# Dilated-attention q and k transposes moved from TensorE and PSUM to ScalarE 16-bit planes and DMA transposes

A Trainium2 kernel in raw Bass, reviewed for correctness before it was run.

## The reference

~~~python
import jax, jax.numpy as jnp
from jax import lax
import numpy as np
D_MODEL = 2048
BATCH = 1
SEQ = 256
DEPTH = 1
N_HEADS_MLA = 8
Q_LORA = 512
KV_LORA = 256
MLA_NOPE = 128
MLA_ROPE = 64
MLA_V = 128
MLA_QK = MLA_NOPE + MLA_ROPE
DIL_GROUPS = ((128, 1), (512, 4), (2048, 16))
N_DIL_GROUPS = len(DIL_GROUPS)
N_HEADS_DIL = 8
DIL_HEAD = 128
DIL_ROT = DIL_HEAD // 4
ROPE_THETA = 500000.0
D_FF = 5632
PLE_DIM = 256
EPS = 1e-6
Q_BLOCK = 128
NEG = -1e30
OFF_CQ = 0
OFF_CKV = OFF_CQ + Q_LORA
OFF_KR = OFF_CKV + KV_LORA
OFF_DIL = OFF_KR + MLA_ROPE
DIL_QKV = N_DIL_GROUPS * 3 * N_HEADS_DIL * DIL_HEAD
OFF_GATE = OFF_DIL + DIL_QKV
N_BRANCH = 2
D_IN = OFF_GATE + N_BRANCH * D_MODEL
kernel_name = "hybrid_mla_dilated_gated_macaron"
def rmsnorm(x, g):
    xf = x.astype(jnp.float32)
    y = xf * lax.rsqrt(jnp.mean(xf * xf, axis=-1, keepdims=True) + EPS)
    return (y * g.astype(jnp.float32)).astype(x.dtype)
def rope(x, pos):
    rd = x.shape[-1]
    half = rd // 2
    inv = ROPE_THETA ** (-jnp.arange(half, dtype=jnp.float32) * 2.0 / rd)
    ang = pos.astype(jnp.float32)[..., None] * inv
    cos = jnp.cos(ang)[:, :, None, :]
    sin = jnp.sin(ang)[:, :, None, :]
    xf = x.astype(jnp.float32)
    x1, x2 = xf[..., :half], xf[..., half:]
    return jnp.concatenate([x1 * cos - x2 * sin, x2 * cos + x1 * sin], axis=-1).astype(x.dtype)
def swiglu(h, wg, wu, wd):
    return (jax.nn.silu(h @ wg) * (h @ wu)) @ wd
def causal_block_attention(q, k, v):
    B, S, H, Dq = q.shape
    nq = S // Q_BLOCK
    qb = q.reshape(B, nq, Q_BLOCK, H, Dq).transpose(1, 0, 2, 3, 4)
    starts = jnp.arange(nq, dtype=jnp.int32) * Q_BLOCK
    kpos = jnp.arange(S, dtype=jnp.int32)
    def one_block(args):
        qi, s0 = args
        sc = jnp.einsum('bqhd,bkhd->bhqk', qi, k).astype(jnp.float32)
        qpos = s0 + jnp.arange(Q_BLOCK, dtype=jnp.int32)
        mask = kpos[None, :] <= qpos[:, None]
        pr = jax.nn.softmax(jnp.where(mask[None, None], sc, NEG), axis=-1)
        return jnp.einsum('bhqk,bkhd->bqhd', pr.astype(v.dtype), v)
    out = lax.map(one_block, (qb, starts))
    return out.transpose(1, 0, 2, 3, 4).reshape(B, S, H, v.shape[-1])
def dilated_window_attention(q, k, v, dil, n):
    B, S, H, Dh = q.shape
    L = S // dil
    Lp = -(-L // n) * n
    nb = Lp // n
    def phase_major(t):
        t = t.reshape(B, L, dil, H, Dh).transpose(0, 2, 1, 3, 4)
        return jnp.pad(t, ((0, 0), (0, 0), (0, Lp - L), (0, 0), (0, 0)))
    def windows(t):
        t = jnp.pad(phase_major(t), ((0, 0), (0, 0), (n, 0), (0, 0), (0, 0)))
        t = t.reshape(B, dil, nb + 1, n, H, Dh)
        return jnp.concatenate([t[:, :, :-1], t[:, :, 1:]], axis=3)
    qb = phase_major(q).reshape(B, dil, nb, n, H, Dh)
    kw = windows(k)
    vw = windows(v)
    sc = jnp.einsum('brnqhc,brnkhc->brnhqk', qb, kw).astype(jnp.float32)
    i = jnp.arange(n)[:, None]
    j = jnp.arange(2 * n)[None, :]
    dist = i + n - j
    band = (dist >= 0) & (dist <= n)
    keyok = ((jnp.arange(nb)[:, None] - 1) * n + jnp.arange(2 * n)[None, :]) >= 0
    valid = (band[None] & keyok[:, None, :])[None, None, :, None]
    m = jnp.max(jnp.where(valid, sc, NEG), axis=-1)
    e = jnp.where(valid, jnp.exp(sc - m[..., None]), 0.0)
    l = jnp.sum(e, axis=-1)
    o = jnp.einsum('brnhqk,brnkhc->brnqhc', (e / l[..., None]).astype(v.dtype), vw)
    o = o.reshape(B, dil, Lp, H, Dh)[:, :, :L].transpose(0, 2, 1, 3, 4).reshape(B, S, H, Dh)
    def back(s):
        s = s.transpose(0, 1, 2, 4, 3).reshape(B, dil, Lp, H)[:, :, :L]
        return s.transpose(0, 2, 1, 3).reshape(B, S, H)
    return o, back(m), back(l)
def setup_inputs(seed: int = 0) -> dict:
    key = jax.random.key(seed)
    ks = jax.random.split(key, 32)
    f32 = jnp.float32
    def nrm(k, shape, fan):
        return jax.random.normal(k, shape, f32) * fan ** -0.5
    def gain(k, shape):
        return 1.0 + 0.1 * jax.random.normal(k, shape, f32)
    Dp = DEPTH
    return {
        "x": jax.random.normal(ks[0], (BATCH, SEQ, D_MODEL), f32),
        "p": jax.random.normal(ks[1], (DEPTH, BATCH, SEQ, PLE_DIM), f32),
        "positions": jnp.arange(SEQ, dtype=jnp.int32)[None, :]
        + jax.random.randint(ks[2], (BATCH, 1), 0, 4096, dtype=jnp.int32),
        "g_ffn1": gain(ks[3], (Dp, D_MODEL)),
        "w1_gate": nrm(ks[4], (Dp, D_MODEL, D_FF), D_MODEL),
        "w1_up": nrm(ks[5], (Dp, D_MODEL, D_FF), D_MODEL),
        "w1_down": nrm(ks[6], (Dp, D_FF, D_MODEL), D_FF),
        "g_mix": gain(ks[7], (Dp, D_MODEL)),
        "w_in": nrm(ks[8], (Dp, D_MODEL, D_IN), D_MODEL),
        "g_cq": gain(ks[9], (Dp, Q_LORA)),
        "w_uq": nrm(ks[10], (Dp, Q_LORA, N_HEADS_MLA * MLA_QK), Q_LORA),
        "g_ckv": gain(ks[11], (Dp, KV_LORA)),
        "w_ukv": nrm(ks[12], (Dp, KV_LORA, N_HEADS_MLA * (MLA_NOPE + MLA_V)), KV_LORA),
        "g_q_mla": gain(ks[13], (Dp, MLA_QK)),
        "g_k_mla": gain(ks[14], (Dp, MLA_QK)),
        "g_q_dil": gain(ks[15], (Dp, N_DIL_GROUPS, DIL_HEAD)),
        "g_k_dil": gain(ks[16], (Dp, N_DIL_GROUPS, DIL_HEAD)),
        "w_br_mla": nrm(ks[17], (Dp, N_HEADS_MLA * MLA_V, D_MODEL), N_HEADS_MLA * MLA_V),
        "w_br_dil": nrm(ks[18], (Dp, N_HEADS_DIL * DIL_HEAD, D_MODEL), N_HEADS_DIL * DIL_HEAD),
        "w_o": nrm(ks[19], (Dp, D_MODEL, D_MODEL), D_MODEL),
        "g_ffn2": gain(ks[20], (Dp, D_MODEL)),
        "w2_gate": nrm(ks[21], (Dp, D_MODEL, D_FF), D_MODEL),
        "w2_up": nrm(ks[22], (Dp, D_MODEL, D_FF), D_MODEL),
        "w2_down": nrm(ks[23], (Dp, D_FF, D_MODEL), D_FF),
        "g_ple": gain(ks[24], (Dp, D_MODEL)),
        "w_ple_gate": nrm(ks[25], (Dp, D_MODEL, D_MODEL), D_MODEL),
        "w_ple_proj": nrm(ks[26], (Dp, PLE_DIM, D_MODEL), PLE_DIM),
    }
def reference(x, p, positions, g_ffn1, w1_gate, w1_up, w1_down, g_mix, w_in, g_cq, w_uq,
              g_ckv, w_ukv, g_q_mla, g_k_mla, g_q_dil, g_k_dil, w_br_mla, w_br_dil, w_o,
              g_ffn2, w2_gate, w2_up, w2_down, g_ple, w_ple_gate, w_ple_proj):
    B, S, _ = x.shape
    scale_mla = MLA_QK ** -0.5
    scale_dil = DIL_HEAD ** -0.5
    for i in range(DEPTH):
        x = x + 0.5 * swiglu(rmsnorm(x, g_ffn1[i]), w1_gate[i], w1_up[i], w1_down[i])
        h = rmsnorm(x, g_mix[i])
        proj = h @ w_in[i]
        cq = rmsnorm(proj[..., OFF_CQ:OFF_CKV], g_cq[i])
        q = (cq @ w_uq[i]).reshape(B, S, N_HEADS_MLA, MLA_QK)
        ckv = rmsnorm(proj[..., OFF_CKV:OFF_KR], g_ckv[i])
        kv = (ckv @ w_ukv[i]).reshape(B, S, N_HEADS_MLA, MLA_NOPE + MLA_V)
        k_nope, v = kv[..., :MLA_NOPE], kv[..., MLA_NOPE:]
        k_rope = jnp.broadcast_to(proj[:, :, None, OFF_KR:OFF_DIL], (B, S, N_HEADS_MLA, MLA_ROPE))
        k = jnp.concatenate([k_nope, k_rope], axis=-1)
        q = rmsnorm(q, g_q_mla[i])
        k = rmsnorm(k, g_k_mla[i])
        q = jnp.concatenate([q[..., :MLA_NOPE], rope(q[..., MLA_NOPE:], positions)], axis=-1) * scale_mla
        k = jnp.concatenate([k[..., :MLA_NOPE], rope(k[..., MLA_NOPE:], positions)], axis=-1)
        o_mla = causal_block_attention(q, k, v).reshape(B, S, N_HEADS_MLA * MLA_V)
        dqkv = proj[..., OFF_DIL:OFF_GATE].reshape(B, S, N_DIL_GROUPS, 3, N_HEADS_DIL, DIL_HEAD)
        outs, ms, ls = [], [], []
        for g, (win, dil) in enumerate(DIL_GROUPS):
            qg = rmsnorm(dqkv[:, :, g, 0], g_q_dil[i, g])
            kg = rmsnorm(dqkv[:, :, g, 1], g_k_dil[i, g])
            vg = dqkv[:, :, g, 2]
            qg = jnp.concatenate([rope(qg[..., :DIL_ROT], positions), qg[..., DIL_ROT:]], axis=-1) * scale_dil
            kg = jnp.concatenate([rope(kg[..., :DIL_ROT], positions), kg[..., DIL_ROT:]], axis=-1)
            o, m, l = dilated_window_attention(qg, kg, vg, dil, win // dil)
            outs.append(o)
            ms.append(m)
            ls.append(l)
        m_all = jnp.stack(ms, axis=0)
        l_all = jnp.stack(ls, axis=0)
        wgt = l_all * jnp.exp(m_all - jnp.max(m_all, axis=0, keepdims=True))
        wgt = wgt / jnp.sum(wgt, axis=0, keepdims=True)
        o_dil = jnp.einsum('gbsh,gbshc->bshc', wgt.astype(x.dtype), jnp.stack(outs, axis=0))
        o_dil = o_dil.reshape(B, S, N_HEADS_DIL * DIL_HEAD)
        gates = jax.nn.sigmoid(proj[..., OFF_GATE:].reshape(B, S, N_BRANCH, D_MODEL))
        merged = gates[:, :, 0] * (o_mla @ w_br_mla[i]) + gates[:, :, 1] * (o_dil @ w_br_dil[i])
        x = x + merged @ w_o[i]
        x = x + 0.5 * swiglu(rmsnorm(x, g_ffn2[i]), w2_gate[i], w2_up[i], w2_down[i])
        ple_gate = jax.nn.sigmoid(rmsnorm(x, g_ple[i]) @ w_ple_gate[i])
        x = x + ple_gate * (p[i] @ w_ple_proj[i])
    return x
_drawn_inputs = setup_inputs
def setup_inputs(seed=0):
    import zlib
    import numpy as np
    out = dict(_drawn_inputs(seed))
    spreads = {}
    factors = {'g_cq': 6.361,
     'g_ckv': 4.235,
     'g_q_mla': 6.081,
     'g_k_mla': 6.695,
     'g_q_dil': 6.84,
     'g_k_dil': 7.211,
     'g_ple': 37.093,
     'g_ffn2': 3.411}
    for name, (base, spread) in spreads.items():
        noise = np.random.default_rng([zlib.crc32(name.encode()), seed]).standard_normal(out[name].shape)
        drawn = base * np.exp(spread * noise) if base else spread * noise
        out[name] = __import__('jax').numpy.asarray(drawn.astype(out[name].dtype))
    for name, factor in factors.items():
        out[name] = (out[name] * factor).astype(out[name].dtype)
    return out
~~~

## The kernel before

This version passed the check below.

Parts that the change does not touch are left out, as marked.

~~~python
from contextlib import ExitStack
import concourse.bass as bass
from concourse import mybir
ALU = mybir.AluOpType
ACT = mybir.ActivationFunctionType
AX_X = mybir.AxisListType.X
F32 = mybir.dt.float32
F32R = mybir.dt.float32r
BF16 = mybir.dt.bfloat16
I32 = mybir.dt.int32
U16 = mybir.dt.uint16
ds = bass.ds
P = 128
BANK = 512
SLOTS = 4
UNIT = 1024
EPS = 1e-6
PRIMED = 1
WARM = 6
ROUND = 1.5 * 2.0 ** 23
TWO_PI_1 = 6.28125
TWO_PI_2 = 0.0019340515136718750
TWO_PI_3 = 6.283185307179586 - TWO_PI_1 - TWO_PI_2
PI_DOWN = 3.1415925
class Chain:
    def __init__(self, eng, sem):
        self.eng, self.sem, self.n, self.past = eng, sem, 0, 0
    def __call__(self, ins):
        ins.then_inc(self.sem, 1)
        self.n += 1
        self.eng.wait_ge(self.sem, self.past + self.n)
    def enter(self, i, steps):
        self.past, self.first, self.steps = i * steps, self.n, steps
# ... lines 34 to 36 left out
def hybrid_layer(nc, out, x, p, positions, g_ffn1, w1_gate, w1_up, w1_down, g_mix, w_in, g_cq, w_uq,
# ... lines 38 to 40 left out
    _, S, D = x.shape
    FF = w1_gate.shape[2]
    PLE = p.shape[3]
    LQ, LKV = g_cq.shape[1], g_ckv.shape[1]
    QK = g_q_mla.shape[1]
    GROUPS, HD = g_q_dil.shape[1:]
    NOPE = HD
    ROPE = QK - NOPE
    H = w_br_dil.shape[1] // HD
    ROT = HD // 4
    LAT = LQ + LKV + ROPE
    OFF_GATE = LAT + GROUPS * 3 * H * HD
    NF = inverse_frequencies.shape[1]
    T, KD, KF = S // P, D // P, FF // P
    HQ, HK = H * QK // 2, H * (NOPE + HD) // 2
    assert T == 2 and D == 2 * UNIT and H * HD == UNIT and NF == ROPE // 2 + ROT // 2
    SCALE_MLA, SCALE_DIL = QK ** -0.5, HD ** -0.5
    NG = LQ // P + LKV // P
    FFN_TURNS, FFN_BODY = FF // BANK, 2 * KD // 2
    MERGE_TURNS, MERGE_BODY = D // BANK, 2 * (KD // 2 + H // 2)
# ... lines 61 to 65 left out
    UNITS = sum(counts)
    DOWN_ORDER = (0, 1, 2, 11, 3, 4, 16, 5, 17, 6, 18, 7, 19, 8, 20, 9, 21, 10, 12, 13, 14, 15)
    DOWN_PAIRS = (11, 16, 17, 18, 19, 20, 21)
    LAST_FAST = 2 * DOWN_ORDER.index(DOWN_PAIRS[-1])
    EARLY_CHUNKS = 8
    assert sorted(DOWN_ORDER) == list(range(KF // 2))
    assert all(n % SLOTS == 0 for n in counts)
    with ExitStack() as ctx:
        def sem(name):
            return ctx.enter_context(nc.semaphore(name))
        def sb(name, shape, dt=F32):
            return ctx.enter_context(nc.sbuf_tensor(name, shape, dt))
        ps = ctx.enter_context(nc.psum_tensor("ps", [P, 8, BANK], F32))
        flat = ps[:, :, :].rearrange("p b c -> p (b c)")
        def banks(b, width):
            return flat[:, b * BANK:b * BANK + width]
        ident = sb("ident", [P, P])
# ... lines 83 to 90 left out
        KB = 1024
# ... lines 92 to 111 left out
        FH, FL = at("FH", 0, [P, 4, 3, P], F32R), at("FL", 6 * KB, [P, 4, 3, P], F32R)
        sums, ends = at("sums", 12 * KB, [P, 4, BANK]), at("ends", 20 * KB, [P, 4, BANK])
        TH, TL = at("TH", 28 * KB, [P, 4, BANK], F32R), at("TL", 36 * KB, [P, 4, BANK], F32R)
# ... lines 115 to 127 left out
        junk = at("junk", 88 * KB, [P, UNIT])
        grow_1, grow_rest = at("grow_1", 16 * KB, [KD, P]), at("grow_rest", 17 * KB, [3 * KD + NG + 2, P])
        angle, turns, freq = (at(n, 96 * KB + 256 * j, [P, NF]) for j, n in enumerate(("angle", "turns", "freq")))
        pos_i, pos_f = at("pos_i", 96 * KB + 768, [P, T], I32), at("pos_f", 96 * KB + 800, [P, T])
        q_tok, kv_tok = at("q_tok", 0, [P, T, H * QK]), at("kv_tok", 16 * KB, [P, T, H * (NOPE + HD)])
        cTh, cTl = at("cTh", 32 * KB, [P, NG, S], F32R), at("cTl", 38 * KB, [P, NG, S], F32R)
        nT = at("nT", 32 * KB, [P, H, 2, S])
        rh = at("rh", 48 * KB, [P, T, 2, H, ROPE])
        rT = at("rT", 56 * KB, [P, 2, H // 2, S])
        sq = at("sq", 56 * KB, [P, H * QK])
        tmpA, tmpB = at("tmpA", 62 * KB, [P, H, ROPE // 2]), at("tmpB", 63 * KB, [P, H, ROPE // 2])
        k_rot = at("k_rot", 96 * KB, [P, T, ROPE])
        c_tok = at("c_tok", 88 * KB, [P, T, LAT])
        prob_m, pT_m = at("prob_m", 88 * KB, [P, 2, 2 * P]), at("pT_m", 90 * KB, [P, 2 * P])
        om = at("om", 0, [P, H, 2, S], F32R)
        omh, oml = om[:, :, 0, :], om[:, :, 1, :]
        qT, kT = at("qT", 16 * KB, [P, H, GROUPS, S]), at("kT", 40 * KB, [P, H, GROUPS, S])
        vd = at("vd", 64 * KB, [P, GROUPS, T * UNIT])
        tok = at("tok", 88 * KB, [P, T, UNIT])
        ropeA, ropeB = (at(n, 96 * KB + 512 * j, [P, H, ROT // 2]) for j, n in enumerate(("ropeA", "ropeB")))
        prob_d, pT_d = at("prob_d", 88 * KB, [P, 2, 6 * P]), at("pT_d", 94 * KB, [P, 6 * P])
        sg_first = at("sg_first", 97 * KB, [P, T, BANK])
        od = at("od", 16 * KB, [P, H, 2, S], F32R)
        odh, odl = od[:, :, 0, :], od[:, :, 1, :]
        mTh, mTl = at("mTh", 48 * KB, [P, KD, S], F32R), at("mTl", 64 * KB, [P, KD, S], F32R)
        am = at("am", 80 * KB, [P, T, BANK])
        ends_m = at("ends_m", 84 * KB, [P, 4, BANK])
        TH_m, TL_m = at("TH_m", 32 * KB, [P, 4, BANK], F32R), at("TL_m", 40 * KB, [P, 4, BANK], F32R)
        sums_m = at("sums_m", 40 * KB, [P, 4, BANK])
        whole_m, forms_m = at("whole_m", 32 * KB, [P, 3, 2, S]), at("forms_m", 40 * KB, [P, 4, 3, P])
        FH_m = at("FH_m", 96 * KB, [P, 4, 3, P], F32R)
        FL_m = [at(f"FL_m{a}", where * KB, [P, 2, 3, P], F32R) for a, where in enumerate((60, 76))]
        sgp = at("sgp", 0, [P, T, UNIT])
        p_tok = at("p_tok", 16 * KB, [P, T, PLE])
        pTh, pTl = at("pTh", 18 * KB, [P, PLE // P, S], F32R), at("pTl", 20 * KB, [P, PLE // P, S], F32R)
        raw_in = [sem(f"raw_in{j}") for j in range(SLOTS)]
        hi_ready, lo_ready = sem("hi_ready"), sem("lo_ready")
        unit_done = sem("unit_done")
        x_first, x_in = sem("x_first"), [sem(f"x_in{j}") for j in range(4)]
        ident_in, row1_in, rows_in, consts_in, gains_in, p_in = (
            sem(n) for n in ("ident_in", "row1_in", "rows_in", "consts_in", "gains_in", "p_in"))
        ones_ready, gains_turned, gcol_ready, angles_ready, tables_ready = (
            sem(n) for n in ("ones_ready", "gains_turned", "gcol_ready", "angles_ready", "tables_ready"))
        ss_ready, var_ready, dev_ready, inv_ready = (sem(n) for n in ("ss_ready", "var_ready", "dev_ready", "inv_ready"))
        turned, tr_hi, tr_lo = sem("turned"), sem("tr_hi"), sem("tr_lo")
        sig_ready, am_ready, a_turned, a_raw, ah_ready, a_ready = (
            sem(n) for n in ("sig_ready", "am_ready", "a_turned", "a_raw", "ah_ready", "a_ready"))
        forms_raw, forms_hi, forms_ready, sums_ready, TH_ready, TL_ready, fast_done, p1_out, g1_free, ends_ready, ups_out, a_forms_raw, a_forms_hi, a_forms_ready, g1_out = (
            sem(n) for n in ("forms_raw", "forms_hi", "forms_ready", "sums_ready", "TH_ready", "TL_ready", "fast_done",
                             "p1_out", "g1_free", "ends_ready", "ups_out", "a_forms_raw", "a_forms_hi", "a_forms_ready", "g1_out"))
        planes_ready, planes_in = sem("planes_ready"), sem("planes_in")
        res_ready = sem("res_ready")
        lat_tok, lat_ss, lat_var, lat_dev, lat_ready = (
            sem(n) for n in ("lat_tok", "lat_ss", "lat_var", "lat_dev", "lat_ready"))
        uq_tok, ukv_tok, uq_tok_1, ukv_tok_1 = (sem(n) for n in ("uq_tok", "ukv_tok", "uq_tok_1", "ukv_tok_1"))
        mla_sq, mla_var, mla_dev, mla_inv, mla_scaled, q_rotated, mla_ready, mla_turned, rT_q, rT_k, nT_even, nT_odd = (
            sem(n) for n in ("mla_sq", "mla_var", "mla_dev", "mla_inv", "mla_scaled", "q_rotated", "mla_ready",
                             "mla_turned", "rT_q", "rT_k", "nT_even", "nT_odd"))
        dil_tok, dil_sq, dil_ss, dil_var, dil_dev, dil_ready, dil_turned, dil_T, dil_v = (
            sem(n) for n in ("dil_tok", "dil_sq", "dil_ss", "dil_var", "dil_dev", "dil_ready", "dil_turned",
                             "dil_T", "dil_v"))
        score_done, masked, exp_done, prob_ready, prob_turned, pT_ready, pv_done, o_hi, o_lo = (
            sem(n) for n in ("score_done", "masked", "exp_done", "prob_ready", "prob_turned", "pT_ready",
                             "pv_done", "o_hi", "o_lo"))
        gate_out, msig_ready, mprod_ready, m_sum, m_turned, mh_ready, m_ready = (
            sem(n) for n in ("gate_out", "msig_ready", "mprod_ready", "m_sum", "m_turned", "mh_ready", "m_ready"))
        m_forms_raw, m_forms_hi, m_forms_ready, m_p1_out, m_g1_free, m_ends = (
            sem(n) for n in ("m_forms_raw", "m_forms_hi", "m_forms_ready", "m_p1_out", "m_g1_free", "m_ends"))
        p_turned, p_hi, p_lo, psig_ready, psig_used, last_done, last_used, out_ready, out_done = (
            sem(n) for n in ("p_turned", "p_hi", "p_lo", "psig_ready", "psig_used", "last_done", "last_used",
                             "out_ready", "out_done"))
        dve_step = sem("dve_step")
        ssq = small[:, 0:4]
        var, dev, inv, nwt = (small[:, 4 + 2 * j:6 + 2 * j] for j in range(4))
        css, cvar, cdev, cinv, cnwt = (small[:, 12 + 4 * j:16 + 4 * j] for j in range(5))
        mss, mvar, mdev, minv, mnwt = (small[:, 32 + 32 * j:64 + 32 * j] for j in range(5))
        dss, dvar, ddev, dinv, dnwt = (small[:, 32 + 32 * j:48 + 32 * j] for j in range(5))
        s_max, s_bias, s_sum, s_inv = (small[:, 192 + 16 * j:208 + 16 * j] for j in range(4))
        kss_m = small[:, 10:12]
        FAST_TURNS, FAST_PAIRS = range(1, FFN_TURNS - 1), (1, 3, 5)
        LATE_BLOCKS = FFN_TURNS - len(FAST_TURNS)
# ... lines 209 to 211 left out
        TURN_FASTS = len(FAST_TURNS) * len(FAST_PAIRS)
        FFN_FASTS = TURN_FASTS + 2 * len(DOWN_PAIRS)
        MERGE_PAIRS, GATES = (2, 4, 6), 2 * (KD // 2)
        FASTS = FFN_FASTS + (MERGE_TURNS - 1) * len(MERGE_PAIRS)
# ... lines 216 to 231 left out
        CHUNK_HIGHS = (4, 5, 6, 8, 9, 10, 12, 13)
# ... lines 233 to 239 left out
        LAST = [(0, 0, BANK, 4), (0, BANK, UNIT, 5), (1, 0, BANK, 6), (1, BANK, BANK + S, 7), (1, BANK + S, UNIT, 0)]
        PAIRS = [r * KD // 2 + (NG // 2 if r >= 2 else 0) for r in range(4)]
        C_PAIRS = PAIRS[1] + KD // 2
        block = ctx.enter_context(nc.Block())
        @block.sync
        def _(sp):
# ... lines 246 to 266 left out
            def load_tables():
# ... lines 268 to 270 left out
                for dst, src in ((gq_mla, g_q_mla[0]), (gk_mla, g_k_mla[0])):
                    sp.dma_start(dst[:, :], src.partition_broadcast(P)).then_inc(gains_in, 16)
                for dst, src in ((gq_dil, g_q_dil[0]), (gk_dil, g_k_dil[0])):
                    sp.dma_start(dst[:, :, :], src.partition_broadcast(P)).then_inc(gains_in, 16)
                sp.dma_start(m_mla[:, :], mla_masks).then_inc(gains_in, 16)
                sp.dma_start(m_dil[:, :, :], dil_masks.rearrange("p (g c) -> p g c", g=GROUPS)).then_inc(gains_in, 16)
# ... lines 277 to 309 left out
            Q_COLS, K_COLS, V_COLS = (LAT + a * UNIT for a in range(3))
# ... lines 311 to 348 left out
            j = 0
            for h in range(2):
                for k in range(KD):
                    wide(U_PLE + j, j, w_ple_gate, k, h * UNIT)
                    j += 1
                for k in range(PLE // P):
                    wide(U_PLE + j, j, w_ple_proj, k, h * UNIT)
                    j += 1
            for t in range(T):
                sp.wait_ge(res_ready, PRIMED + 12 + t + 1)
                sp.dma_start(out[0, t * P:(t + 1) * P, 0:UNIT], res[:, t, 0:UNIT]).then_inc(out_done, 16)
            for n, (t, c0, c1, b) in enumerate(LAST):
                sp.wait_ge(out_ready, n + 1)
                sp.dma_start(out[0, t * P:(t + 1) * P, UNIT + c0:UNIT + c1], res[:, t, UNIT + c0:UNIT + c1])\
                  .then_inc(out_done, 16)
            sp.wait_ge(out_done, (T + len(LAST)) * 16)
        @block.gpsimd
        def _(pool):
            for s in (a_ready, res_ready, dil_turned, dil_T, dil_ready, m_ready, mprod_ready):
                pool.sem_inc(s, PRIMED)
            pool.memset(ones[:, :], 1.0).then_inc(ones_ready, 1)
        @block.tensor
        def _(pe):
            def wide_tile(j, t, k, hi, lo, b0, width, K):
                s = j % SLOTS
                cols = [(c, min(width, c + BANK)) for c in range(0, width, BANK)]
                xh, xl = hi[:, k, t * P:(t + 1) * P], lo[:, k, t * P:(t + 1) * P]
                for a, w, first, last in ((xh, wh, k == 0, False), (xh, wl, False, False), (xl, wh, False, k == K - 1)):
                    for m, (c, e) in enumerate(cols):
                        mm = pe.matmul(ps[:, b0 + 2 * t + m, 0:e - c], a, w[:, s, c:e], start=first, stop=last)
                return mm
            def wide_unit(n, j, k, hi, lo, b0, width, K):
                pe.wait_ge(lo_ready, n + 1)
                for t in range(T):
                    mm = wide_tile(j, t, k, hi, lo, b0, width, K)
                mm.then_inc(unit_done, 1)
            def square_unit(n, j, k, hi, lo, b0, K):
                pe.wait_ge(lo_ready, n + 1)
                s = j % SLOTS
                for t in range(T):
                    for kk in range(2):
# ... lines 390 to 394 left out
                        mm = pe.matmul(ps[:, b0 + t, :], xl, wh[:, s, c], start=False, stop=last)
                mm.then_inc(unit_done, 1)
            def turn_blocks(src, b0, done):
                for c in range(BANK // P):
                    for t in range(T):
                        c0 = (c % 2) * S + t * P
                        mm = pe.transpose(ps[:, b0 + c // 2, c0:c0 + P], src[:, t, c * P:(c + 1) * P], ident[:, :])
                mm.then_inc(done, 1)
            def turn(src, pairs, b0):
                for n, p in enumerate(pairs):
                    for s in range(2):
                        for t in range(T):
                            mm = pe.transpose(ps[:, b0 + n, s * S + t * P:s * S + (t + 1) * P],
                                              src[:, t, (2 * p + s) * P:(2 * p + s + 1) * P], ident[:, :])
                    mm.then_inc(turned, 1)
            LEFT, RIGHT = range(KD // 4), range(KD // 4, KD // 2)
            def entry(r, j):
                if j == 0 and r:
                    pe.wait_ge(tr_lo, 2 * PAIRS[r] + KD // 2)
                if j == (2 if r else 3):
# ... lines 415 to 418 left out
                    else:
                        pe.wait_ge(res_ready, PRIMED + 4 * r)
                    turn(res, RIGHT, 4)
            def gate_up(u0, f):
                r = 2 * f
                for j in range(KD // 2):
# ... lines 425 to 429 left out
                    if f == 0 and j == KD // 2 - 1:
                        pe.wait_ge(rows_in, 16 * 7)
                        n = 3 * KD + NG + 2
                        pe.transpose(ps[:, 7, 0:n], grow_rest[:, :], ident[0:n, 0:n]).then_inc(gains_turned, 1)
                    square_unit(u0 + j, j, 2 * j, hTh, hTl, 0, KD)
                pe.wait_ge(gcol_ready, 2)
# ... lines 436 to 495 left out
            def down(u0, hi, lo, K, r, ready, blocks, last_turn):
                chunks = 0
                for half in range(2):
                    for i in range(K):
# ... lines 500 to 502 left out
                        if half == 0 and k // 4 >= chunks:
                            chunks = k // 4 + 1
                            pe.wait_ge(ready, PRIMED + blocks + chunks)
                        if half == 1 and i == 0 and K == KF:
                            pe.wait_ge(g1_out, r - 1 + 1)
# ... lines 508 to 534 left out
            def score(first, u, scores, bank):
# ... lines 536 to 538 left out
                for c, keys, parts in scores(h, t):
                    for m, (q, k) in enumerate(parts):
                        mm = pe.matmul(flat[:, bank * BANK + c:bank * BANK + c + keys], q, k,
                                       start=(m == 0), stop=(m == len(parts) - 1))
                mm.then_inc(score_done, 1)
            def attention(first, scores, values, n_keys, prob, pT, score_bank, turned_bank, out_bank, between):
                def output(u):
# ... lines 546 to 550 left out
                    for m in range(n):
                        mm = pe.matmul(ps[:, out_bank + u % 2, 0:P], values(h, t, m), pT[:, m * P:(m + 1) * P],
                                       start=(m == 0), stop=(m == n - 1))
                    mm.then_inc(pv_done, 1)
                for u, (h, t) in enumerate(items):
                    if u + 1 < len(items):
# ... lines 557 to 560 left out
                    for m in range(n_keys * (t + 1)):
                        mm = pe.transpose(flat[:, turned_bank * BANK + m * P:turned_bank * BANK + (m + 1) * P],
                                          prob[:, u % 2, m * P:(m + 1) * P], ident[:, :])
                    mm.then_inc(prob_turned, 1)
                    if u:
                        output(u - 1)
# ... lines 567 to 574 left out
            pe.wait_ge(row1_in, 16)
            pe.transpose(ps[:, 2, 0:KD], grow_1[:, :], ident[0:KD, 0:KD]).then_inc(gains_turned, 1)
            for _ in range(WARM // 2):
                pe.matmul(ps[:, 3, 0:P], ones[:, :], ones[:, :], start=True, stop=True)
# ... lines 579 to 596 left out
            for h in range(2):
                if h:
                    pe.wait_ge(dil_v, 2)
                for k in range(LQ // P):
                    wide_unit(U_UQ + h * (LQ // P) + k, k, k, cTh, cTl, 4 * h, HQ, LQ // P)
            ch, cl = cTh[:, LQ // P:NG, :], cTl[:, LQ // P:NG, :]
            for h in range(2):
                pe.wait_ge(uq_tok, h + 1)
                pe.wait_ge(uq_tok_1, h + 1)
                for k in range(LKV // P):
                    wide_unit(U_UKV + h * (LKV // P) + k, h * (LKV // P) + k, k, ch, cl, 4 * h, HK, LKV // P)
            def turn_heads(heads):
                for h in heads:
                    b, c0 = 4 + h % 4, h * (NOPE + HD)
                    for t in range(T):
                        pe.transpose(ps[:, b, t * P:(t + 1) * P], q_tok[:, t, h * QK:h * QK + NOPE], ident[:, :])
                    for t in range(T):
                        mm = pe.transpose(ps[:, b, S + t * P:S + (t + 1) * P], kv_tok[:, t, c0:c0 + NOPE], ident[:, :])
                    mm.then_inc(mla_turned, 1)
            def mla_scores(h, t):
                q0, r0 = t * P, (h % 2) * ROPE
# ... lines 618 to 622 left out
            for k in range(KD):
                if k == 10:
# ... lines 625 to 627 left out
                    for a in range(2):
                        for h2 in range(H // 2):
                            for t in range(T):
                                c0 = (h2 % 2) * S + t * P
                                mm = pe.transpose(ps[:, 4 + 2 * a + h2 // 2, c0:c0 + P],
                                                  rh[:, t, a, 2 * h2:2 * h2 + 2, :].rearrange("p h c -> p (h c)"),
                                                  ident[:, :])
                        mm.then_inc(mla_turned, 1)
                if k == 12:
                    pe.wait_ge(rT_q, 1)
# ... lines 638 to 640 left out
                if k == 14:
                    pe.wait_ge(nT_even, H // 4)
                    pe.wait_ge(nT_odd, H // 4)
                    turn_heads(range(H // 2, H))
                if k == 15:
                    pe.wait_ge(nT_even, H // 2)
                    pe.wait_ge(nT_odd, H // 2)
                    score(0, 0, mla_scores, 4)
                wide_unit(U_V1 + k, k, k, hTh, hTl, 0, UNIT, KD)
            def mla_values(h, t, m):
                c0 = h * (NOPE + HD) + NOPE
                return kv_tok[:, m, c0:c0 + HD]
            def first_q(u):
                if u == 0:
                    pe.wait_ge(dil_v, 4)
                wide_unit(U_QK + u, u, u, hTh, hTl, 0, UNIT, KD)
            assert len(items) == KD
            attention(0, mla_scores, mla_values, 1, prob_m, pT_m, 4, 5, 6, first_q)
            def qk_pass(s, a, u0, at_last=None):
                for k in range(KD):
                    if k == KD - 1 and at_last:
                        at_last()
                    if k == 11:
                        pe.wait_ge(dil_ready, PRIMED + 2 * s)
                        for h in range(H):
                            for t in range(T):
                                c0 = (4 - 4 * a) * BANK + h * S + t * P
                                mm = pe.transpose(flat[:, c0:c0 + P], tok[:, t, h * HD:(h + 1) * HD], ident[:, :])
                        mm.then_inc(dil_turned, 1)
                    wide_unit(u0 + k, k, k, hTh, hTl, 4 * a, UNIT, KD)
            pe.wait_ge(o_lo, len(items))
            with pe.Fori(0, GROUPS - 1) as g:
                pe.wait_ge(dil_T, PRIMED + 4 * g)
                qk_pass(2 * g + 1, 1, U_QK + KD + g * (2 * KD))
                pe.wait_ge(dil_T, PRIMED + 4 * g + 2)
                qk_pass(2 * g + 2, 0, U_QK + 2 * KD + g * (2 * KD))
            last = 2 * GROUPS - 1
            pe.wait_ge(dil_T, PRIMED + 2 * last - 2)
            qk_pass(last, 1, U_QK + last * KD)
            def dil_scores(h, t):
                keys = (t + 1) * P
                for g in range(GROUPS):
                    yield g * keys, keys, [(qT[:, h, g, t * P:(t + 1) * P], kT[:, h, g, 0:keys])]
            def dil_values(h, t, m):
                g, tk = m // (t + 1), m % (t + 1)
                return vd[:, g, tk * UNIT + h * HD:tk * UNIT + (h + 1) * HD]
            def first_scores():
                pe.wait_ge(dil_T, PRIMED + 4 * GROUPS)
                score(len(items), 0, dil_scores, 4)
            pe.wait_ge(dil_T, PRIMED + 2 * last)
            qk_pass(last + 1, 0, U_V2, first_scores)
            def first_gates(u):
                if u == 0:
                    pe.wait_ge(dil_v, 6)
                if u == KD // 2:
                    pe.wait_ge(gate_out, 1)
                square_unit(U_MERGE + u, u, 2 * (u % (KD // 2)), hTh, hTl, 2, KD)
            attention(len(items), dil_scores, dil_values, GROUPS, prob_d, pT_d, 4, 6, 0, first_gates)
            j = KD
            pe.wait_ge(masked, 2 * len(items))
            pe.wait_ge(pT_ready, 2 * len(items))
            for part, (hi, lo) in enumerate(((omh, oml), (odh, odl))):
                if part:
                    pe.wait_ge(o_lo, 2 * len(items))
                for k in range(0, H, 2):
                    square_unit(U_MERGE + j, j, k, hi, lo, 4 + 2 * part, H)
                    j += 1
            for i in range(1, MERGE_TURNS):
                u = U_MERGE + i * MERGE_BODY
# ... lines 710 to 713 left out
                for p in range(KD // 2):
                    if p == MERGE_PAIRS[0]:
                        pe.wait_ge(m_forms_ready, 1)
                        pe.wait_ge(mprod_ready, PRIMED + 2 * i)
                        pe.wait_ge(m_ready, PRIMED + i)
                    if p in MERGE_PAIRS:
                        q = MERGE_PAIRS.index(p)
# ... lines 721 to 723 left out
                    else:
                        square_unit(u + 2 * p, 2 * p, 2 * p, hTh, hTl, 0, KD)
                        if p == 0:
                            pe.wait_ge(m_sum, i)
                            pe.wait_ge(m_ready, PRIMED + i - 1)
                            turn_blocks(gs, 6, m_turned)
                        square_unit(u + 2 * p + 1, 2 * p + 1, 2 * p, hTh, hTl, 2, KD)
# ... lines 731 to 741 left out
            for h in range(2):
                if h:
                    pe.wait_ge(psig_ready, 2)
                for k in range(KD):
                    if h == 0:
# ... lines 747 to 749 left out
                        if k == 10:
                            pe.wait_ge(p_in, 16)
                            pe.wait_ge(tr_lo, 2 * PAIRS[3] + KD)
                            for t in range(T):
                                for c in range(PLE // P):
                                    mm = pe.transpose(ps[:, 5, c * S + t * P:c * S + (t + 1) * P],
                                                      p_tok[:, t, c * P:(c + 1) * P], ident[:, :])
                            mm.then_inc(p_turned, 1)
                    wide_unit(U_PLE + j, j, k, hTh, hTl, 0, UNIT, KD)
                    j += 1
# ... lines 760 to 768 left out
            for t, c0, c1, b in LAST:
# ... lines 770 to 772 left out
                for k in range(PLE // P):
                    s, ph, pl = (j + k) % SLOTS, pTh[:, k, t * P:(t + 1) * P], pTl[:, k, t * P:(t + 1) * P]
                    for m, (a, w) in enumerate(((ph, wh), (ph, wl), (pl, wh))):
                        mm = pe.matmul(o, a, w[:, s, c0:c1], start=(k + m == 0),
                                       stop=(k == PLE // P - 1 and m == 2))
                mm.then_inc(last_done, 1)
        @block.scalar
        def _(act):
            act.dma_start(ident[:, :], identity).then_inc(ident_in, 16)
            act.dma_start(grow_1[:, :], g_ffn1[0].rearrange("(k p) -> k p", p=P)).then_inc(row1_in, 16)
            act.wait_ge(ones_ready, 1)
# ... lines 784 to 791 left out
            def ahead(n, j):
                split(n + SLOTS, j)
            def root(src, dst, ready, count, done):
                act.wait_ge(ready, count)
                act.activation(dst, src, ACT.Sqrt).then_inc(done, 1)
            def high(dst, g0, before, pairs, b0):
                for n, p in enumerate(pairs):
                    act.wait_ge(turned, before + p + 1)
# ... lines 800 to 803 left out
            LEFT, RIGHT = range(KD // 4), range(KD // 4, KD // 2)
            def squares(r, half):
                for t in range(T):
# ... lines 807 to 810 left out
                    else:
                        act.wait_ge(res_ready, PRIMED + 4 * (r - 1) + 2 * half + t + 1)
                    if 4 * r + 2 * half + t:
                        act.wait_ge(ss_ready, 4 * r + 2 * half + t)
# ... lines 815 to 930 left out
            def v_tile(g, b0):
                act.wait_ge(unit_done, (U_V0, U_V1, U_V2)[g] + KD)
                act.activation(vd[:, g, 0:UNIT], banks(b0, UNIT), ACT.Copy, scale=inv[:, 0:1]).then_inc(dil_v, 1)
            def square_heads(t, src, step, width):
                a = 0 if src is q_tok else 1
# ... lines 936 to 953 left out
            def attention(first, prob, pT, oh, n_keys, scale, turned_bank, out_bank, between):
# ... lines 955 to 959 left out
                for u, (h, t) in enumerate(items):
# ... lines 961 to 963 left out
                    if u:
                        act.wait_ge(pv_done, first + u)
                    act.activation(pT[:, 0:n], banks(turned_bank, n), ACT.Copy).then_inc(pT_ready, 1)
                    if u + 1 < len(items):
                        exp(first, u + 1, prob, n_keys, scale)
# ... lines 969 to 991 left out
            for t in range(T):
                act.activation(c_tok[:, t, :], banks(2 * t, LAT), ACT.Copy, scale=inv[:, t:t + 1]).then_inc(lat_tok, 1)
            act.wait_ge(lat_tok, T)
            for t in range(T):
# ... lines 996 to 1007 left out
            for h in range(2):
                for k in range(LQ // P):
                    ahead(U_UQ + h * (LQ // P) + k, k)
                act.activation(q_tok[:, 0, h * HQ:(h + 1) * HQ], banks(4 * h, HQ), ACT.Copy).then_inc(uq_tok, 1)
            for h in range(2):
                for k in range(LKV // P):
                    ahead(U_UKV + h * (LKV // P) + k, h * (LKV // P) + k)
                    if k == 0:
                        square_heads(h, q_tok, QK, QK)
                act.activation(kv_tok[:, 0, h * HK:(h + 1) * HK], banks(4 * h, HK), ACT.Copy).then_inc(ukv_tok, 1)
            for k in range(KD):
                if k == KD - 1:
# ... lines 1020 to 1035 left out
                        v = src[:, t, h * step:h * step + NOPE]
                        last = act.activation(v, v, ACT.Copy, scale=minv[:, c:c + 1])
                    last.then_inc(mla_scaled, 1)
                if k == 9:
                    act.wait_ge(mla_turned, 1)
                    act.activation(rT[:, 0, :, :].rearrange("p h s -> p (h s)"), banks(4, UNIT), ACT.Copy)\
                       .then_inc(rT_q, 1)
                if k in (11, 13):
                    for h in range((k - 11) * 2, (k - 11) * 2 + 4, 2):
                        act.wait_ge(mla_turned, 2 + h + 1)
                        for a in range(2):
                            ins = act.activation(nT[:, h, a, :], ps[:, 4 + h % 4, a * S:(a + 1) * S], ACT.Copy,
                                                 scale=gcol[:, 4 * KD + NG + a:4 * KD + NG + a + 1])
                        ins.then_inc(nT_even, 1)
                if k == KD - 2:
                    exp(0, 0, prob_m, 1, SCALE_MLA)
            attention(0, prob_m, pT_m, omh, 1, SCALE_MLA, 5, 6, lambda u: ahead(U_QK + u, u))
            def evict(s, a):
                act.wait_ge(dil_turned, PRIMED + s)
                for t in range(T):
                    act.activation(tok[:, t, :], banks(4 * a + 2 * t, UNIT), ACT.Copy, scale=inv[:, t:t + 1])\
                       .then_inc(dil_tok, 1)
                act.wait_ge(dil_tok, 2 * s + 2)
                for t in range(T):
                    act.activation(banks(4 * a + 2 * t, UNIT), tok[:, t, :], ACT.Square).then_inc(dil_sq, 1)
            def follow(s, a, g, k):
                if k == 2:
                    root(dvar, ddev, dil_var, s + 1, dil_dev)
                if k == 11:
                    act.wait_ge(dil_turned, PRIMED + s + 1)
                    for e in range(2):
                        heads = slice(e * H // 2, (e + 1) * H // 2)
                        act.activation((qT, kT)[a][:, heads, ds(g, 1), :].rearrange("p h a s -> p h (a s)"),
                                       banks(4 * a + 2 * e, UNIT).rearrange("p (h s) -> p h s", s=S), ACT.Copy)\
                           .then_inc(dil_T, 1)
            evict(0, 0)
            with act.Fori(0, GROUPS - 1) as g:
                for k in range(KD):
                    ahead(U_QK + KD + g * (2 * KD) + k, k)
                    follow(2 * g, 0, g, k)
                evict(2 * g + 1, 1)
                for k in range(KD):
                    ahead(U_QK + 2 * KD + g * (2 * KD) + k, k)
                    follow(2 * g + 1, 1, g, k)
                evict(2 * g + 2, 0)
            last = 2 * GROUPS - 1
            for k in range(KD):
                ahead(U_QK + last * KD + k, k)
                follow(last - 1, 0, GROUPS - 1, k)
            evict(last, 1)
            for k in range(KD):
                if k == KD - 1:
                    v_tile(GROUPS - 1, 0)
# ... lines 1089 to 1101 left out
            def gate(b0, units, products):
                act.wait_ge(unit_done, units)
                act.wait_ge(mprod_ready, products)
                for t in range(T):
                    last = act.activation(sg[:, t, :], ps[:, b0 + t, :], ACT.Sigmoid, scale=inv[:, t:t + 1])
# ... lines 1107 to 1109 left out
            for j in range(KD, MERGE_BODY):
# ... lines 1111 to 1114 left out
                if j == MERGE_BODY - 4:
                    act.wait_ge(m_forms_raw, 1)
                    act.wait_ge(mprod_ready, PRIMED + 1)
                    act.activation(FH_m[:, :, :, :], forms_m[:, :, :, :], ACT.Copy).then_inc(m_forms_hi, 1)
            for i in range(1, MERGE_TURNS):
                for v in range(MERGE_BODY):
# ... lines 1121 to 1129 left out
                    if v == 2 * MERGE_PAIRS[-1] + 1:
                        act.wait_ge(fast_done, fasts_merge(n) + 1)
                        act.wait_ge(mprod_ready, PRIMED + 2 * i)
                        act.activation(ends_m[:, 0, :], ps[:, 4, :], ACT.Copy).then_inc(m_p1_out, 1)
                    if v == GATES + 1:
# ... lines 1135 to 1146 left out
            for h in range(2):
                for k in range(KD + PLE // P):
# ... lines 1149 to 1155 left out
                    if k == KD - 1:
# ... lines 1157 to 1159 left out
                        for t in range(T):
                            if h:
                                act.wait_ge(res_ready, PRIMED + 12 + t + 1)
                            act.activation(sgp[:, t, :], banks(2 * t, UNIT), ACT.Sigmoid, scale=inv[:, t:t + 1])\
                               .then_inc(psig_ready, 1)
                    j += 1
        @block.vector
        def _(dve):
# ... lines 1168 to 1174 left out
            def rsqrt(v, s, y, tmp, ready, count):
# ... lines 1176 to 1179 left out
                return dve.scalar_tensor_tensor(out=y, in0=tmp, scalar=1.5, in1=y, op0=ALU.add, op1=ALU.mult)
            def rest(dst, hi, g0, before, pairs, b0):
                for n, p in enumerate(pairs):
                    dve.wait_ge(tr_hi, 2 * (before + p) + 2)
# ... lines 1184 to 1188 left out
            LEFT, RIGHT = range(KD // 4), range(KD // 4, KD // 2)
# ... lines 1190 to 1559 left out
            FOLLOW_STEPS = 4 + T * 3
# ... lines 1561 to 1688 left out
_INS = ['x', 'p', 'positions', 'g_ffn1', 'w1_gate', 'w1_up', 'w1_down', 'g_mix', 'w_in', 'g_cq', 'w_uq',
        'g_ckv', 'w_ukv', 'g_q_mla', 'g_k_mla', 'g_q_dil', 'g_k_dil', 'w_br_mla', 'w_br_dil', 'w_o', 'g_ffn2',
        'w2_gate', 'w2_up', 'w2_down', 'g_ple', 'w_ple_gate', 'w_ple_proj']
def constants(np, bf16):
    P, NEG, THETA = 128, -1e30, 500000.0
# ... lines 1694 to 1708 left out
def kernel(**inputs):
# ... lines 1710 to 1716 left out
    aps = {name: nc.dram_tensor(f"in_{name}", a.shape, mybir.dt.from_np(a.dtype), kind="ExternalInput").ap()
           for name, a in arrays.items()}
    out = nc.dram_tensor("out_x", arrays["x"].shape, F32, kind="ExternalOutput").ap()
# ... lines 1720 to 1723 left out
~~~

## The change

The normalised q and k tiles of the dilated groups are no longer transposed on TensorE. ScalarE splits each fp32 token tile into two uint16 planes, a DMA transpose issued from the same engine turns all 16 blocks at once, and ScalarE interleaves the planes back into `qT` and `kT`. This frees TensorE for the projection matmuls. It also lets the PSUM halves be reused as soon as `dil_ready` shows that the squares have been consumed.

~~~diff
--- before.py
+++ after.py
@@ -142,9 +142,13 @@
         om = at("om", 0, [P, H, 2, S], F32R)
         omh, oml = om[:, :, 0, :], om[:, :, 1, :]
         qT, kT = at("qT", 16 * KB, [P, H, GROUPS, S]), at("kT", 40 * KB, [P, H, GROUPS, S])
         vd = at("vd", 64 * KB, [P, GROUPS, T * UNIT])
+        qT_16, kT_16 = (a[:, :, :, :].bitcast(U16).rearrange("p h g (s b) -> p h g s b", b=2) for a in (qT, kT))
         tok = at("tok", 88 * KB, [P, T, UNIT])
+        tok_16 = tok[:, :, :].bitcast(U16).rearrange("p t (c b) -> p t c b", b=2)
+        planes_t = at("planes_t", 97 * KB, [P, 2, UNIT], U16)
+        tok_T = [at(f"tok_T{t}", (88 + 4 * t) * KB, [P, 2, H, P], U16) for t in range(T)]
         ropeA, ropeB = (at(n, 96 * KB + 512 * j, [P, H, ROT // 2]) for j, n in enumerate(("ropeA", "ropeB")))
         prob_d, pT_d = at("prob_d", 88 * KB, [P, 2, 6 * P]), at("pT_d", 94 * KB, [P, 6 * P])
         sg_first = at("sg_first", 97 * KB, [P, T, BANK])
         od = at("od", 16 * KB, [P, H, 2, S], F32R)
@@ -182,10 +186,10 @@
         uq_tok, ukv_tok, uq_tok_1, ukv_tok_1 = (sem(n) for n in ("uq_tok", "ukv_tok", "uq_tok_1", "ukv_tok_1"))
         mla_sq, mla_var, mla_dev, mla_inv, mla_scaled, q_rotated, mla_ready, mla_turned, rT_q, rT_k, nT_even, nT_odd = (
             sem(n) for n in ("mla_sq", "mla_var", "mla_dev", "mla_inv", "mla_scaled", "q_rotated", "mla_ready",
                              "mla_turned", "rT_q", "rT_k", "nT_even", "nT_odd"))
-        dil_tok, dil_sq, dil_ss, dil_var, dil_dev, dil_ready, dil_turned, dil_T, dil_v = (
-            sem(n) for n in ("dil_tok", "dil_sq", "dil_ss", "dil_var", "dil_dev", "dil_ready", "dil_turned",
+        dil_tok, dil_sq, dil_ss, dil_var, dil_dev, dil_ready, tok_apart, tok_in, dil_T, dil_v = (
+            sem(n) for n in ("dil_tok", "dil_sq", "dil_ss", "dil_var", "dil_dev", "dil_ready", "tok_apart", "tok_in",
                              "dil_T", "dil_v"))
         score_done, masked, exp_done, prob_ready, prob_turned, pT_ready, pv_done, o_hi, o_lo = (
             sem(n) for n in ("score_done", "masked", "exp_done", "prob_ready", "prob_turned", "pT_ready",
                              "pv_done", "o_hi", "o_lo"))
@@ -363,9 +367,9 @@
                   .then_inc(out_done, 16)
             sp.wait_ge(out_done, (T + len(LAST)) * 16)
         @block.gpsimd
         def _(pool):
-            for s in (a_ready, res_ready, dil_turned, dil_T, dil_ready, m_ready, mprod_ready):
+            for s in (a_ready, res_ready, dil_T, dil_ready, m_ready, mprod_ready):
                 pool.sem_inc(s, PRIMED)
             pool.memset(ones[:, :], 1.0).then_inc(ones_ready, 1)
         @block.tensor
         def _(pe):
@@ -655,29 +659,22 @@
                     pe.wait_ge(dil_v, 4)
                 wide_unit(U_QK + u, u, u, hTh, hTl, 0, UNIT, KD)
             assert len(items) == KD
             attention(0, mla_scores, mla_values, 1, prob_m, pT_m, 4, 5, 6, first_q)
-            def qk_pass(s, a, u0, at_last=None):
+            def qk_pass(a, u0, at_last=None):
                 for k in range(KD):
                     if k == KD - 1 and at_last:
                         at_last()
-                    if k == 11:
-                        pe.wait_ge(dil_ready, PRIMED + 2 * s)
-                        for h in range(H):
-                            for t in range(T):
-                                c0 = (4 - 4 * a) * BANK + h * S + t * P
-                                mm = pe.transpose(flat[:, c0:c0 + P], tok[:, t, h * HD:(h + 1) * HD], ident[:, :])
-                        mm.then_inc(dil_turned, 1)
                     wide_unit(u0 + k, k, k, hTh, hTl, 4 * a, UNIT, KD)
             pe.wait_ge(o_lo, len(items))
             with pe.Fori(0, GROUPS - 1) as g:
-                pe.wait_ge(dil_T, PRIMED + 4 * g)
-                qk_pass(2 * g + 1, 1, U_QK + KD + g * (2 * KD))
-                pe.wait_ge(dil_T, PRIMED + 4 * g + 2)
-                qk_pass(2 * g + 2, 0, U_QK + 2 * KD + g * (2 * KD))
+                pe.wait_ge(dil_ready, PRIMED + 4 * g)
+                qk_pass(1, U_QK + KD + g * (2 * KD))
+                pe.wait_ge(dil_ready, PRIMED + 4 * g + 2)
+                qk_pass(0, U_QK + 2 * KD + g * (2 * KD))
             last = 2 * GROUPS - 1
-            pe.wait_ge(dil_T, PRIMED + 2 * last - 2)
-            qk_pass(last, 1, U_QK + last * KD)
+            pe.wait_ge(dil_ready, PRIMED + 2 * last - 2)
+            qk_pass(1, U_QK + last * KD)
             def dil_scores(h, t):
                 keys = (t + 1) * P
                 for g in range(GROUPS):
                     yield g * keys, keys, [(qT[:, h, g, t * P:(t + 1) * P], kT[:, h, g, 0:keys])]
@@ -685,11 +682,12 @@
                 g, tk = m // (t + 1), m % (t + 1)
                 return vd[:, g, tk * UNIT + h * HD:tk * UNIT + (h + 1) * HD]
             def first_scores():
                 pe.wait_ge(dil_T, PRIMED + 4 * GROUPS)
+                pe.wait_ge(dil_ready, PRIMED + 4 * GROUPS)
                 score(len(items), 0, dil_scores, 4)
-            pe.wait_ge(dil_T, PRIMED + 2 * last)
-            qk_pass(last + 1, 0, U_V2, first_scores)
+            pe.wait_ge(dil_ready, PRIMED + 2 * last)
+            qk_pass(0, U_V2, first_scores)
             def first_gates(u):
                 if u == 0:
                     pe.wait_ge(dil_v, 6)
                 if u == KD // 2:
@@ -1050,9 +1048,8 @@
                 if k == KD - 2:
                     exp(0, 0, prob_m, 1, SCALE_MLA)
             attention(0, prob_m, pT_m, omh, 1, SCALE_MLA, 5, 6, lambda u: ahead(U_QK + u, u))
             def evict(s, a):
-                act.wait_ge(dil_turned, PRIMED + s)
                 for t in range(T):
                     act.activation(tok[:, t, :], banks(4 * a + 2 * t, UNIT), ACT.Copy, scale=inv[:, t:t + 1])\
                        .then_inc(dil_tok, 1)
                 act.wait_ge(dil_tok, 2 * s + 2)
@@ -1060,15 +1057,29 @@
                     act.activation(banks(4 * a + 2 * t, UNIT), tok[:, t, :], ACT.Square).then_inc(dil_sq, 1)
             def follow(s, a, g, k):
                 if k == 2:
                     root(dvar, ddev, dil_var, s + 1, dil_dev)
-                if k == 11:
-                    act.wait_ge(dil_turned, PRIMED + s + 1)
-                    for e in range(2):
-                        heads = slice(e * H // 2, (e + 1) * H // 2)
-                        act.activation((qT, kT)[a][:, heads, ds(g, 1), :].rearrange("p h a s -> p h (a s)"),
-                                       banks(4 * a + 2 * e, UNIT).rearrange("p (h s) -> p h s", s=S), ACT.Copy)\
-                           .then_inc(dil_T, 1)
+                if k == 6:
+                    heads_apart(s, 0)
+                if k == 10:
+                    heads_together(s, a, g, 0)
+                    heads_apart(s, 1)
+                if k == 13:
+                    heads_together(s, a, g, 1)
+            def heads_apart(s, t):
+                act.wait_ge(dil_ready, PRIMED + 2 * s + t + 1)
+                for b in range(2):
+                    ins = act.activation(planes_t[:, b, :], tok_16[:, t, :, b], ACT.Copy)
+                ins.then_inc(tok_apart, 1)
+                act.wait_ge(tok_apart, 2 * s + t + 1)
+                act.dma_start_transpose(tok_T[t][:, :, :, :].rearrange("p b h s -> p (b h) s"),
+                                        planes_t[:, :, :].rearrange("p b c -> p (b c)")).then_inc(tok_in, 16)
+            def heads_together(s, a, g, t):
+                act.wait_ge(tok_in, 16 * (2 * s + t + 1))
+                for b in range(2):
+                    dst = (qT_16, kT_16)[a][:, :, ds(g, 1), t * P:(t + 1) * P, b].rearrange("p h a s -> p h (a s)")
+                    ins = act.activation(dst, tok_T[t][:, b, :, :], ACT.Copy)
+                ins.then_inc(dil_T, 1)
             evict(0, 0)
             with act.Fori(0, GROUPS - 1) as g:
                 for k in range(KD):
                     ahead(U_QK + KD + g * (2 * KD) + k, k)
~~~

## The check

The check is the build for the chip, then a run in the instruction-level simulator with its race detector on. The run must end, and the outputs must be finite and agree with the reference within bounds. The ways it can end:

A. it passes
B. a data race: two accesses to the same memory (SBUF, PSUM or DRAM) that nothing orders, a PSUM bank conflict among them
C. a semaphore race: a wait that different increments can meet, or an increment or clear that is not ordered with a wait and can change what the wait sees
D. deadlock or hang: instructions wait on each other for ever, whether the build finds the cycle, the simulator stops, or the run times out
E. NaN or inf turns up in an output or on the way
F. wrong values: finite, but they differ from the reference by more than the check allows
G. a read of memory that was never written or still holds another tile's data, or an access out of bounds
H. the build refuses the kernel: no space, an operand or instruction that the hardware rules do not allow, or a check of the builder such as low-precision accumulation
I. the chip stops the program with an error

## The review, before the run

**SBUF placement.** `tok` covers 88–96 KB. `tok_T[t]` is 2·8·128·2 B = 4 KB at 88 + 4t KB, so it lies exactly over `tok[:, t, :]`. `planes_t` covers 97–101 KB, and `ropeA`/`ropeB` end at 97 KB. `sg_first` and `FH_m` share the `planes_t` range but belong to the later merge phase. `FH_m` already reaches 102 KB, so the arena is large enough.

**DMA transpose over `tok`.** The DMA overwrites bytes that DVE wrote and ScalarE read. `act.wait_ge(dil_ready, PRIMED + 2 * s + t + 1)` orders it after DVE. `act.wait_ge(tok_apart, 2 * s + t + 1)` orders it after both plane copies. Safe if DVE increments `dil_ready` once per tile. The old PE wait of two per pass and the `T * 3` in `FOLLOW_STEPS` fit that.

**Single `planes_t`.** Tile 1's copies follow `heads_together(s, a, g, 0)`, which waits for tile 0's DMA. The next pass follows the wait at `k == 13`. Two transposes are never in flight together, so no `tok_in` threshold of 16·(2s+t+1) can be met by a mixture of two DMAs. It also keeps one transpose stream in this phase.

**`evict` without `dil_turned`.** PE no longer reads `tok`. ScalarE itself reads `tok_T` before it reaches the next `evict` in program order, and both DMAs have been waited for. The matmul-to-evict order still comes from the slot wait inside `ahead`, as in the `q_tok` eviction.

**PSUM banks.** Pass s uses banks 0–3 when even and 4–7 when odd, so pass s needs pass s−2 drained.
- Pass 2g+1 waits for `PRIMED + 4 * g`: passes up to 2g−1 are done.
- Pass 2g+2 waits for `+ 4 * g + 2`: passes up to 2g are done.
- Pass 5 waits for +8: passes 0–3 are done.
- V2 waits for +10: passes 0–4 are done.

DVE sums the squares before it normalises, so `dil_ready` covers ScalarE's eviction and square writes as well as DVE's reads. `first_scores` waits for +12 on both semaphores before it uses bank 4.

**`dil_T`.** Two increments per pass over six passes give 12, matching `PRIMED + 4 * GROUPS`. Each increment sits on the second plane's copy.

**Priming.** The `dil_ready` prime precedes the pool memset, and ScalarE waits for `ones_ready` first. A threshold of 2 therefore cannot be met by two DVE increments without the prime. `tok_apart` and `tok_in` start at 0 and their waits start at 1 and 16.

**`qT`/`kT` over MLA buffers.** The first write is at `k == 10` of pass 1. By then `ahead` has waited for pass-1 units, which PE issues after MLA attention.

**Layout and numerics.** Plane column b·1024 + h·128 + c becomes `tok_T[c, b, h, s]`, and this lands at `qT[c, h, g, t·128+s]`, half b. The uint16 values pass exactly through ScalarE's fp32 datapath. Both halves are written before PE reads them.

**Progress.** ScalarE now blocks at `k == 6` for tile 0 and at `k == 10` for tile 1. DVE needs ScalarE's high parts for later units, so it must finish tile 0 by its own turn 6 and tile 1 by turn 10. The old PE wait before unit 11 already forced the tile 1 bound. Tile 0 comes earlier, but the DVE body is not shown.

**Build.** `"p h a s -> p h (a s)"` now merges a size-1 dimension of step 512 with a 128-long dimension of step 2. It needs the builder to ignore singleton steps. The SBUF-to-SBUF uint16 transpose with a 3-D output must also be accepted. `U16`, `planes_ready` and `planes_in` were there before the change, which suggests the idiom is already in use.

**Least trusted place.** The `k == 6` wait against DVE's unseen schedule, then the singleton merge.

A 69%, B 6%, C 2%, D 7%, E 1%, F 4%, G 2%, H 8%, I 1%.

Forecast: A

## The result

The version failed with a data race.

~~~text
RaceCondition: Single-core race (core 0)
WRITE(tok_120) without proper synchronization with prior op READ(tok_T1_123) which is Activation instruction #737, but this WRITE is only synchronized with Activation instructions through #734.
Prior Instruction I-15779 : ACT Activation out=[dt.uint16@qT_117_set:R[Activation_tmp_15777][[12288, 128], [1536, 8], [2, 128]]] in=[dt.uint16@tok_T1_123_set:[[2048, 128], [1, 1024]], 0, 1, 0] func=ActivationFunctionType.Copy 
Current Instruction I-15796 : ACT Activation out=[dt.float32@tok_120_set+1024:[[2048, 128], [1, 1024]]] in=[dt.float32@ps_set+3072:[[4096, 128], [1, 1024]], 0, dt.float32@small_set+9:[[256, 128], [1, 1]], 0] func=ActivationFunctionType.Copy  update:S[dil_tok]++1
~~~

## The repair

A later version passed the same check. Against the failing version:

~~~diff
--- before.py
+++ after.py
@@ -1043,50 +1043,51 @@
                         act.wait_ge(mla_turned, 2 + h + 1)
                         for a in range(2):
                             ins = act.activation(nT[:, h, a, :], ps[:, 4 + h % 4, a * S:(a + 1) * S], ACT.Copy,
                                                  scale=gcol[:, 4 * KD + NG + a:4 * KD + NG + a + 1])
                         ins.then_inc(nT_even, 1)
                 if k == KD - 2:
                     exp(0, 0, prob_m, 1, SCALE_MLA)
             attention(0, prob_m, pT_m, omh, 1, SCALE_MLA, 5, 6, lambda u: ahead(U_QK + u, u))
             def evict(s, a):
+                act.wait_ge(dil_T, PRIMED + 2 * s)
                 for t in range(T):
                     act.activation(tok[:, t, :], banks(4 * a + 2 * t, UNIT), ACT.Copy, scale=inv[:, t:t + 1])\
                        .then_inc(dil_tok, 1)
                 act.wait_ge(dil_tok, 2 * s + 2)
                 for t in range(T):
                     act.activation(banks(4 * a + 2 * t, UNIT), tok[:, t, :], ACT.Square).then_inc(dil_sq, 1)
             def follow(s, a, g, k):
                 if k == 2:
                     root(dvar, ddev, dil_var, s + 1, dil_dev)
                 if k == 6:
                     heads_apart(s, 0)
-                if k == 10:
+                if k == 9:
                     heads_together(s, a, g, 0)
                     heads_apart(s, 1)
-                if k == 13:
+                if k == 12:
                     heads_together(s, a, g, 1)
             def heads_apart(s, t):
                 act.wait_ge(dil_ready, PRIMED + 2 * s + t + 1)
                 for b in range(2):
                     ins = act.activation(planes_t[:, b, :], tok_16[:, t, :, b], ACT.Copy)
                 ins.then_inc(tok_apart, 1)
                 act.wait_ge(tok_apart, 2 * s + t + 1)
                 act.dma_start_transpose(tok_T[t][:, :, :, :].rearrange("p b h s -> p (b h) s"),
                                         planes_t[:, :, :].rearrange("p b c -> p (b c)")).then_inc(tok_in, 16)
             def heads_together(s, a, g, t):
                 act.wait_ge(tok_in, 16 * (2 * s + t + 1))
                 for b in range(2):
                     dst = (qT_16, kT_16)[a][:, :, ds(g, 1), t * P:(t + 1) * P, b].rearrange("p h a s -> p h (a s)")
                     ins = act.activation(dst, tok_T[t][:, b, :, :], ACT.Copy)
                 ins.then_inc(dil_T, 1)
             evict(0, 0)
-            with act.Fori(0, GROUPS - 1) as g:
+            for g in range(GROUPS - 1):
                 for k in range(KD):
                     ahead(U_QK + KD + g * (2 * KD) + k, k)
                     follow(2 * g, 0, g, k)
                 evict(2 * g + 1, 1)
                 for k in range(KD):
                     ahead(U_QK + 2 * KD + g * (2 * KD) + k, k)
                     follow(2 * g + 1, 1, g, k)
                 evict(2 * g + 2, 0)
             last = 2 * GROUPS - 1
~~~

## Which parts matter

Each of these was run through the same check:

- only the part of the repair at lines 1052 to 1052 (from `for t in range(T):`) of the failing version: passed the check
- only the part of the repair at lines 1063 to 1066 (from `if k == 10:`) of the failing version: failed with a data race, as before
- only the part of the repair at lines 1083 to 1083 (from `with act.Fori(0, GROUPS - 1) as g:`) of the failing version: failed with a data race, as before

## Why

**The fault.** `evict` overwrites `tok` while ScalarE's own last reads of the same bytes are ordered before it only by program order. The change lays `tok_T` over `tok`:

`tok_T = [at(f"tok_T{t}", (88 + 4 * t) * KB, [P, 2, H, P], U16) for t in range(T)]`

`tok_T[1]` covers 92–96 KB, exactly the bytes of `tok[:, 1, :]`. The change also deletes `act.wait_ge(dil_turned, PRIMED + s)` from `evict`. That wait had ordered TensorE's reads of `tok`. The new reader is ScalarE, and nothing took the wait's place.

**Reading the message.**
- The prior read starts at offset 0 of `tok_T1`, so it is the `b == 0` copy of `heads_together(s, a, g, 1)`. It writes `qT` at a register-held offset, so it comes from `follow(2 * g, 0, g, k)` in the loop, at `k == 13`.
- The write goes to `tok` + 1024, which is `t == 1`. It reads `ps` + 3072 = 6 · 512, which is `banks(4 * a + 2 * t, UNIT)` with `a == 1`. This is `evict(2 * g + 1, 1)`, right after that pass's turns.

**Why tile 1 and not tile 0.** Tile 0's copies run at `k == 10`, ahead of `heads_apart(s, 1)`. Its `act.wait_ge(tok_apart, 2 * s + t + 1)` waits for later ScalarE work and so covers them. After tile 1's copies at `k == 13`, no such self-wait is visible before `evict`.

**Why "only … through #734".** The other order back to ScalarE runs through the units. `ahead` calls `split(n + SLOTS, j)` with `SLOTS` = 4, so the high part of a pass's last unit, 15, is issued at turn 11. Completion of unit 15 proves ScalarE only up to that point. Counting back from #737, with one activation per split, the splits of turns 13, 12 and 11 are #736, #735 and #734. The body of `split` is left out, so this count is an inference, but it fits the numbers.

**What repairs it.** The added line is `act.wait_ge(dil_T, PRIMED + 2 * s)`. `dil_T` rises twice per pass, on the second plane copy of each tile. The threshold therefore means that both tiles of every pass before `s` have been read. For `s == 0` the prime alone meets it. Added alone, it passed the check. It puts a completion semaphore between the reads and the write, so it supplies the missing order rather than hiding the report.

**What has nothing to do with it.** Moving the copies to `k == 9` and `k == 12` failed alone with a data race. That fits the count: the tile 1 copies after turn 12's `ahead` still come later than turn 11's split. Replacing `act.Fori` with a Python loop also failed alone, since unrolling adds no order.

**Not settled.** The message does not say which trip was reported. The same sequence precedes `evict(2 * g + 2, 0)` and `evict(last, 1)`; whether those would be reported separately was not run.

## On a chip

Nothing shown settles whether a chip would go wrong. The Trainium skill's "PSUM — Partial Sum Buffer" page calls ScalarE's queue strict FIFO, and its "VectorE: DVE Perf Modes" page measures stale data for same-engine reads after writes, while this is a write after a read with two turns' splits and another eviction in between. If the write did overtake the read, `qT` or `kT` for tile 1 would take wrong values silently.

## The review in hindsight

The step that went wrong is: "ScalarE itself reads `tok_T` before it reaches the next `evict` in program order, and both DMAs have been waited for." It took issue order on one engine for completed order. The DMA waits are also beside the point, because the reads in question come after those waits.

The code showed otherwise. `evict` itself waits on ScalarE's own `dil_tok` before its `Square` pass, ScalarE waits on its own `lat_tok`, and the class `Chain` waits after each increment on its own engine. At these places the kernel orders same-engine hazards with self-waits.

The review had already found that `tok_T[t]` lies "exactly over `tok[:, t, :]`". The next step was to ask which wait follows the `k == 13` copies. The visible `split(n + SLOTS, j)` and the last `tok_apart` wait both reach back only to work issued before them.

The doubt went instead to the `k == 6` wait and the singleton merge, and neither was reported. The `dil_T` count of two per pass was right, and it is the count the repair uses.

## What to carry to other kernels

When a change moves a buffer's reader from one engine to another, do not drop the wait that guarded its reuse: replace it with one on the new reader's completion, even if reader and next writer are now the same engine. This check reported a same-engine write after read that only program order separated. For each aliased pair, find the last read and ask which semaphore wait before the overwrite covers it. A wait that follows the reader's work by way of another engine reaches back only as far as the latest of the reader's work that the other engine had waited for, here the split issued four turns earlier.
